# A change to a kernel

A Trainium2 kernel in Tile. Each change is traced through the code before it is run; then its result is given, and at the end why.

## The inputs

From the reference program:

~~~python
D_MODEL = 1024
BATCH = 1
SEQ = 256
DEPTH = 2
PLE_DIM = 256
D_FF = 2816
D_RNN = D_MODEL
RNN_BLOCKS = 16
RNN_BW = D_RNN // RNN_BLOCKS
CONV_W = 4
RG_C = 8.0
N_HEADS = 8
HEAD_DIM = 128
D_ATTN = N_HEADS * HEAD_DIM
Q_BLOCK = 128
N_IN = 2 * D_RNN + 3 * D_ATTN + N_HEADS + 2 * D_MODEL
EPS = 1e-6
GRID_W = 64
CTX_LEN = 256
A_HEADS = 4
A_KV_HEADS = 2
B_HEADS = 4
B_KV_HEADS = 2
Q_WIDTH = (A_HEADS + B_HEADS) * HEAD_DIM
KV_WIDTH = 2 * (A_KV_HEADS + B_KV_HEADS) * HEAD_DIM
BLOCK = 128
WINDOW = 128
ROPE_THETA = 10000.0
FNET_GROUPS = 4
CONV_W_2 = 3
N_MOD = 6
N_ATTN_LAYERS = (DEPTH + 1) // 2
N_FOURIER_LAYERS = DEPTH // 2
F32 = jnp.float32
_drawn_inputs = setup_inputs
def setup_inputs(seed=0):
    out = dict(first_inputs(seed))
    for name, value in second_inputs(seed + 1).items():
        if name != "x":
            out[name + "_2"] = value
    return out
def setup_inputs(seed=0):
    import zlib
    import numpy as np
    out = dict(_drawn_inputs(seed))
    spreads = {}
    factors = {'merge_b': 8.0,
     'rg_ba': 8.0,
     'rg_bx': 8.0,
     'q_norm': 6.101,
     'k_norm': 6.807,
     'ple_norm': 4.831,
     'ple_b_gate': 8.0,
     'norm_g_2': 3.253,
     'q_norm_g_2': 8.0,
     'k_norm_g_2': 8.0,
     'sink_2': 64.0,
     'ffn_conv_b_2': 5.802}
    for name, (base, spread) in spreads.items():
        noise = np.random.default_rng([zlib.crc32(name.encode()), seed]).standard_normal(out[name].shape)
        drawn = base * np.exp(spread * noise) if base else spread * noise
        out[name] = __import__('jax').numpy.asarray(drawn.astype(out[name].dtype))
    for name, factor in factors.items():
        out[name] = (out[name] * factor).astype(out[name].dtype)
    return out
~~~

## The kernel

This version passes the check below. Parts that the changes do not touch are left out, as marked.

~~~python
import math
from contextlib import ExitStack
import numpy as np
import concourse.bass as bass
import concourse.tile as tile
from concourse import mybir
from concourse.masks import make_identity
F32 = mybir.dt.float32
F32R = mybir.dt.float32r
I32 = mybir.dt.int32
AF = mybir.ActivationFunctionType
ALU = mybir.AluOpType
PSUM = bass.MemoryType.PSUM
P = 128
S = 256
D = 1024
DFF = 2816
NH = 8
HD = 128
CTX = 256
EPS = 1e-6
BIG = 3.0e38
N_UNITS = 610
N_MOD_UNITS = 224
ROWS = ["ffn1_norm", "mix_norm", "ffn2_norm", "ple_norm", "ple_b_gate"]
ROW_FINAL = 10
SLOTS = {"a": 22, "r": 9, "y": 8, "g": 4, "t": 4, "row": 4, "bg": 2, "bg2": 2, "xn": 4}
BANKS = {"ps": 3, "acc": 4, "bg": 1}
UNIT = 1024
N_W, N_SPLIT = 3, 5
TAIL = 4
C_MB, C_CW, C_CB, C_BA, C_BX, C_LAM, C_FB, C_QG, C_KG = 0, 16, 48, 56, 64, 72, 80, 81, 82
C_L1 = 83
C_FCW, C_FCB = 2 * C_L1, 2 * C_L1 + 132
C_L2 = 176
C_C = 2 * C_L1 + 2 * C_L2
C_CC = C_C + 8
N_COLS = C_CC + 8
class Kernel:
    def __init__(self, tc, A, out):
        self.tc, self.nc, self.A, self.out = tc, tc.nc, A, out
        self.specs, self.mod_specs = [], []
        self.uid = 0
    def nm(self, s):
        self.uid += 1
        return f"{s}_{self.uid}"
    def t(self, tag, shape, dt=F32, bufs=1):
        return self.pool.tile(shape, dt, tag=tag, name=self.nm(tag), bufs=bufs)
    def m2(self, tag, dt=F32):
        return self.t(tag, [P, 512], dt, SLOTS[tag])
    def sm(self, n, dt=F32):
        return self.t("sm" + self.stream, [P, 16], dt, 12)[:, :n]
    def ps(self, tag="ps"):
        return self.psp.tile([P, 512], F32, tag=tag, name=self.nm(tag), bufs=BANKS[tag])
    def raw_unit(self, spec):
        i = len(self.specs)
        self.specs.append(spec)
        w = self.t("w", [P, UNIT], F32, N_W)
        self.nc.sync.dma_start(w, self.A["W"][i])
        return w
    def split(self, w):
        wh = self.t("wh", [P, UNIT], F32R, N_SPLIT)
        self.nc.scalar.copy(wh, w)
        wl = self.t("wl", [P, UNIT], F32R, N_SPLIT)
        self.nc.vector.tensor_tensor(wl, w, wh.bitcast(F32), ALU.subtract)
        return wh, wl
    def unit(self, name, layer, r0, nk, c0, ncol):
        wh, wl = self.split(self.raw_unit((name, layer, r0, nk, c0, ncol)))
        return (
            wh.rearrange("p (k c) -> p k c", k=nk),
            wl.rearrange("p (k c) -> p k c", k=nk),
        )
    def units_a(self, name, layer, c0):
        return [self.unit(name, layer, 256 * j, 2, c0, 512) for j in range(4)]
    def units_b(self, name, layer, c0):
        return [self.unit(name, layer, 0, 8, c0 + P * j, P) for j in range(2)]
    def unit_c(self, name, layer, kc):
        wh, wl = self.unit(name, layer, P * kc, 1, 0, D)
        return wh[:, 0], wl[:, 0]
    def mm3(self, ps, ah, al, bh, bl, start, stop):
        mm = self.nc.tensor.matmul
        mm(ps, ah, bh, start=start, stop=False)
        mm(ps, ah, bl, start=False, stop=False)
        mm(ps, al, bh, start=False, stop=stop)
    def group_a(self, xT, t, us):
        xh, xl = xT
        ps = self.ps()
        tk = slice(t * P, t * P + P)
        for kc in range(8):
            wh, wl = us[kc // 2]
            self.mm3(ps, xh[:, kc, tk], xl[:, kc, tk], wh[:, kc % 2], wl[:, kc % 2], kc == 0, kc == 7)
        return ps
    def group_a2(self, xT, us):
        xh, xl = xT
        ps = [self.ps(), self.ps()]
        for kc in range(8):
            wh, wl = us[kc // 2]
            for t in range(2):
                tk = slice(t * P, t * P + P)
                self.mm3(ps[t], xh[:, kc, tk], xl[:, kc, tk], wh[:, kc % 2], wl[:, kc % 2], kc == 0, kc == 7)
        return ps
    def group_b(self, xT, u):
        ps = self.ps()
        for j in range(2):
            wh, wl = u[j]
            for kc in range(8):
                xh, xl = xT(kc)
                self.mm3(ps[:, j * S : j * S + S], wh[:, kc], wl[:, kc], xh, xl, kc == 0, kc == 7)
        return ps
    def outer_c(self, name, layer, pieces, after, tail=TAIL):
        n = len(pieces)
        acc = [[self.ps("acc"), self.ps("acc")] for _ in range(2)]
        us = {}
        def step(kc, t):
            if kc not in us:
                us[kc] = self.unit_c(name, layer, kc)
            wh, wl = us[kc]
            ph, pl = pieces[kc]
            tk = slice(t * P, t * P + P)
            for hf in range(2):
                c = slice(hf * 512, hf * 512 + 512)
                self.mm3(acc[t][hf], ph[:, tk], pl[:, tk], wh[:, c], wl[:, c],
                         kc == 0, kc == n - 1)
        tail = min(tail, n)
        for kc in range(n - tail):
            step(kc, 0)
            step(kc, 1)
        for t in range(2):
            for kc in range(n - tail, n):
                step(kc, t)
            after(t, acc[t])
    def hi_lo(self, src, hi, lo, eng=None):
        self.nc.scalar.copy(hi, src)
        (eng or self.nc.vector).tensor_tensor(lo, src, hi.bitcast(F32), ALU.subtract)
    def rsqrt(self, v, n):
        nc = self.nc
        i, y, vm, t = self.sm(n, I32), self.sm(n), self.sm(n), self.sm(n)
        nc.vector.tensor_scalar(i, v.bitcast(I32), 1, None, ALU.logical_shift_right)
        nc.vector.tensor_scalar(y.bitcast(I32), i, -1, 0x5F3759DF, ALU.mult, ALU.add)
        nc.vector.tensor_scalar(vm, v, -0.5, None, ALU.mult)
        for _ in range(3):
            if n == 1:
                nc.vector.scalar_tensor_tensor(t, y, y, vm, ALU.mult, ALU.mult)
            else:
                nc.vector.tensor_tensor(t, y, y, ALU.mult)
                nc.vector.tensor_tensor(t, t, vm, ALU.mult)
            nc.vector.scalar_tensor_tensor(y, t, 1.5, y, ALU.add, ALU.mult)
        return y
    def rstd2(self, halves, junk):
        nc = self.nc
        s, v = self.sm(2), self.sm(1)
        for j in range(2):
            nc.scalar.activation(junk[j], halves[j], AF.Square, accum_out=s[:, j : j + 1])
        nc.vector.tensor_tensor(v, s[:, 0:1], s[:, 1:2], ALU.add)
        nc.vector.tensor_scalar(v, v, 1.0 / D, EPS, ALU.mult, ALU.add)
        return self.rsqrt(v, 1)
    def head_rstd(self, ps, nh):
        nc = self.nc
        s, v = self.sm(nh), self.sm(nh)
        for h in range(nh):
            junk = self.t("jk", [P, HD], F32, 2)
            nc.scalar.activation(junk, ps[:, h * HD : h * HD + HD], AF.Square, accum_out=s[:, h : h + 1])
        nc.vector.tensor_scalar(v, s, 1.0 / HD, EPS, ALU.mult, ALU.add)
        return self.rsqrt(v, nh)
    def row(self, src, tag="row"):
        r = [self.m2(tag), self.m2(tag)]
        for j in range(2):
            self.nc.sync.dma_start(r[j], src[:, j * 512 : j * 512 + 512].to_broadcast([P, 512]))
        return r
    def prow(self, name, layer):
        k = ROW_FINAL if layer is None else 2 * ROWS.index(name) + layer
        return self.row(self.A["rows"][k : k + 1, :])
    def normed(self, x, g, sh=None):
        nc = self.nc
        xn = [self.m2("xn"), self.m2("xn")]
        r = self.rstd2(x, xn)
        for j in range(2):
            nc.vector.scalar_tensor_tensor(xn[j], x[j], r, g[j], ALU.mult, ALU.mult)
            if sh is not None:
                nc.vector.tensor_tensor(xn[j], xn[j], sh[j], ALU.add)
        return xn
    def transpose4(self, src, tag="ps"):
        ps = self.ps(tag)
        for c in range(4):
            self.nc.tensor.transpose(ps[:, c * P : c * P + P], src[:, c * P : c * P + P], self.ident)
        return ps
    def to_xT(self, xn, xT, t):
        for j in range(2):
            ps = self.transpose4(xn[j], "acc")
            o = (slice(None), slice(4 * j, 4 * j + 4), slice(t * P, t * P + P))
            self.hi_lo(ps.rearrange("p (k c) -> p k c", k=4), xT[0][o], xT[1][o])
    def new_xT(self):
        return [self.t(f"xT{i}", [P, 8, S], F32R, 1) for i in range(2)]
    def norm_T(self, g, sh=None):
        xT = self.new_xT()
        def tile_(t):
            self.to_xT(self.normed(self.x[t], g, sh), xT, t)
        return xT, tile_
    def add_scaled(self, f):
        def up(t, acc):
            for hf in range(2):
                x = self.x[t][hf]
                self.nc.vector.scalar_tensor_tensor(x, acc[hf], f, x, ALU.mult, ALU.add)
        return up
    def ffn_up(self, name, layer, xT, act, nxt=lambda: None):
        nc = self.nc
        pieces = {}
        ug = self.units_a(name, layer, 0)
        uu = self.units_a(name, layer, DFF)
        sides = []
        for us in (ug, uu):
            pT = [self.ps("acc"), self.ps("acc")]
            pair = self.group_a2(xT, us) if us is uu else None
            for t in range(2):
                ps = pair[t] if pair else self.group_a(xT, t, us)
                a = self.m2("r")
                nc.scalar.copy(a, ps)
                for c in range(4):
                    o = (c % 2) * S + t * P
                    nc.tensor.transpose(pT[c // 2][:, o : o + P], a[:, c * P : c * P + P], self.ident)
            sides.append(pT)
        for j in range(2):
            pieces[2 * j], pieces[2 * j + 1] = act(sides[0][j], sides[1][j], 2 * j)
        xf = lambda kc: (xT[0][:, kc], xT[1][:, kc])
        for c in range(4, 22, 2):
            g = self.group_b(xf, self.units_b(name, layer, c * P))
            u = self.group_b(xf, self.units_b(name, layer, DFF + c * P))
            pieces[c], pieces[c + 1] = act(g, u, c)
        return [pieces[c] for c in range(22)]
    def parts(self, h, tag, eng=None):
        hi, lo = self.m2(tag, F32R), self.m2(tag, F32R)
        self.hi_lo(h, hi, lo, eng)
        return [(hi[:, j * S : j * S + S], lo[:, j * S : j * S + S]) for j in range(2)]
    def swiglu(self, g, u, c):
        nc = self.nc
        s = self.m2("r")
        nc.scalar.activation(s, g, AF.Silu)
        h = self.m2("r")
        nc.vector.tensor_tensor(h, s, u, ALU.mult)
        return self.parts(h, "a", nc.gpsimd)
    def col(self, k, n=1):
        return self.cols[:, k : k + n]
    def softplus_neg(self, lam):
        nc = self.nc
        n = lam.shape[1]
        na, e = self.sm(n), self.sm(n)
        nc.vector.scalar_tensor_tensor(na, lam, -1.0, lam, ALU.mult, ALU.min)
        nc.scalar.activation(e, na, AF.Exp)
        lp = self.sm(n)
        self.log1p_half(lp, e, self.sm)
        m = self.sm(n)
        nc.vector.tensor_scalar(m, lam, -1.0, 0.0, ALU.mult, ALU.max)
        nc.vector.scalar_tensor_tensor(lp, lp, 2.0, m, ALU.mult, ALU.add)
        return lp
# ... lines 255 to 268 left out
    def decay(self, layer, xT):
# ... lines 270 to 272 left out
        wh, wl = self.split(w)
        ps = self.ps("bg")
        for kc in range(8):
# ... lines 276 to 288 left out
        ds = self.dsc.tile([8, S], F32, tag="dsc", name=self.nm("dsc"))
# ... lines 290 to 318 left out
    def heads_T(self, src, scale=None):
        nc = self.nc
        ps = self.transpose4(src, "acc")
        o = self.m2("a")
        if scale is None:
            nc.scalar.copy(o, ps)
        else:
            nc.scalar.activation(o, ps, AF.Copy, scale=scale)
        return o
    def mixer(self, layer, xT, after):
# ... lines 329 to 331 left out
        R, A_ = 2048, 5120
# ... lines 333 to 336 left out
        for which, c0 in ((0, R), (1, R + 1024), (2, R + 2048)):
# ... lines 338 to 356 left out
        yT, oT, gates = [], [], []
# ... lines 358 to 365 left out
        def merge_gates(i):
            sig = []
            for w in range(2):
                ps = self.group_b(xf, self.units_b(name, layer, A_ + 8 + 1024 * w + 256 * i))
                m = self.m2("g")
                for j in range(2):
                    sl = slice(j * S, j * S + S)
                    k = base + C_MB + 8 * w + 2 * i + j
                    nc.scalar.activation(m[:, sl], ps[:, sl], AF.Tanh, scale=0.5, bias=self.colh[:, k : k + 1])
                sig.append(m)
            sigs.append(sig)
        merge_gates(0)
        merge_gates(1)
        for i in range(4):
            sig = sigs[i]
            pa = self.group_b(lambda kc: yT[kc], self.units_b("w_rnn_out", layer, 256 * i))
            nc.vector.scalar_tensor_tensor(sig[0], sig[0], 1.0, pa, ALU.add, ALU.mult)
            pb = self.group_b(lambda kc: oT[kc], self.units_b("w_attn_out", layer, 256 * i))
            nc.vector.scalar_tensor_tensor(sig[1], sig[1], 1.0, pb, ALU.add, ALU.mult)
            nc.vector.tensor_tensor(sig[0], sig[0], sig[1], ALU.add)
            mT += self.parts(sig[0], "a")
            if i < 2:
                merge_gates(i + 2)
        self.stream = "n"
        self.outer_c("w_o", layer, mT, after)
    def recurrent(self, layer, xf, b, gates):
        nc = self.nc
        base = C_L1 * layer
        rxc, thr, thi, tv, rg = [], [], [], [], []
        for i in (2 * b, 2 * b + 1):
            ps = self.group_b(xf, self.units_b("w_in", layer, 256 * i))
            m = self.m2("r")
            for j in range(2):
# ... lines 399 to 402 left out
                for k in range(1, 4):
                    nc.vector.scalar_tensor_tensor(o[:, k:], p_[:, : S - k], cw(3 - k), o[:, k:],
                                                   ALU.mult, ALU.add)
            rxc.append(m)
        for gi, (lst, cb) in enumerate(((thr, C_BA), (thi, C_BX))):
            w = self.t("gate", [P, 512], F32, 1)
            nc.sync.dma_start(w, self.A["gates"][layer, gi, b])
            for i in range(2):
                ps = self.ps("bg")
                m = self.m2("r")
                for j in range(2):
                    c = 4 * b + 2 * i + j
                    sl = slice(j * S, j * S + S)
                    nc.tensor.matmul(ps[:, sl], w[:, (2 * i + j) * P : (2 * i + j + 1) * P], rxc[i][:, sl],
                                     start=True, stop=True)
                    nc.scalar.activation(m[:, sl], ps[:, sl], AF.Tanh, scale=0.5,
                                         bias=self.colh[:, base + cb + c : base + cb + c + 1])
                lst.append(m)
        for i in range(2):
            tt, ee = self.m2("r"), thr[i]
            for j in range(2):
                c = 8 * layer + 4 * b + 2 * i + j
                sl = slice(j * S, j * S + S)
                p2, n4 = self.sp2[:, c : c + 1], self.sp4n[:, c : c + 1]
                nc.scalar.activation(tt[:, sl], thr[i][:, sl], AF.Tanh, scale=p2, bias=p2)
# ... lines 428 to 431 left out
            nc.vector.tensor_scalar(thi[i], thi[i], -1.0, 1.0, ALU.mult, ALU.add)
            tv.append(tt)
        for i in range(2):
            ps = self.group_b(xf, self.units_b("w_in", layer, 1024 + 512 * b + 256 * i))
            m = self.m2("r")
            nc.scalar.copy(m, ps)
            rg.append(m)
        return rxc, thi, tv, rg
    def recurrent_end(self, st):
# ... lines 441 to 447 left out
        for i in range(2):
            nc.vector.tensor_tensor(rxc[i], rxc[i], tv[i], ALU.mult)
            for j in range(2):
                sl = slice(j * S, j * S + S)
                nc.vector.tensor_tensor_scan(tv[i][:, sl], a[i][:, sl], rxc[i][:, sl], 0.0, ALU.mult, ALU.add)
            nc.vector.scalar_tensor_tensor(rg[i], tv[i], 0.5, rg[i], ALU.mult, ALU.mult)
            out += self.parts(rg[i], "y", nc.gpsimd)
        return out
    def attend_pair(self, hp, qk, v, mask):
        nc = self.nc
        po = self.ps("acc")
        for hh in range(2):
            h = 2 * hp + hh
            hs = slice((h % 4) * HD, (h % 4) * HD + HD)
            g = 2 * (h // 4)
            pT = self.ps("acc")
            for t in range(2):
                ps = self.ps("acc")
                for kt in range(t + 1):
                    nc.tensor.matmul(ps[:, kt * P : kt * P + P], qk[0][g + t][:, hs], qk[1][g + kt][:, hs],
# ... lines 468 to 476 left out
            nc.tensor.matmul(o[:, P:], v[g + 1][:, hs], pv[:, 2 * P : 3 * P], start=False, stop=True)
        return self.parts(po, "a")
    def softmax(self, ps, mask, init=-BIG):
        nc = self.nc
        n = ps.shape[1]
        e = self.m2("t")[:, :n]
        m, nm, s = self.sm(1), self.sm(1), self.sm(1)
        if mask is None:
            nc.vector.tensor_reduce(nm, ps, mybir.AxisListType.X, ALU.max, negate=True)
            nc.scalar.activation(e, ps, AF.Exp, bias=nm, accum_out=s)
        else:
            nc.vector.tensor_tensor_reduce(e, ps, mask, 1.0, init, ALU.subtract, ALU.max, m)
            nc.vector.tensor_scalar(nm, m, -1.0, None, ALU.mult)
            nc.scalar.activation(e, e, AF.Exp, bias=nm, accum_out=s)
        if not isinstance(init, float):
            es = self.sm(1)
            nc.scalar.activation(es, init, AF.Exp, bias=nm)
            nc.vector.tensor_tensor(s, s, es, ALU.add)
        r = self.sm(1)
        nc.vector.reciprocal(r, s)
        nc.vector.tensor_scalar(e, e, r, None, ALU.mult)
        return e
    def ple_begin(self, layer):
        nc = self.nc
        pt = self.m2("g")
        nc.sync.dma_start(pt, self.A["pT"][layer])
        pp = self.parts(pt, "g")
        us = [self.unit_c("ple_w_proj", layer, k) for k in range(2)]
        res = []
        for t in range(2):
            tk = slice(t * P, t * P + P)
            for hf in range(2):
                c = slice(hf * 512, hf * 512 + 512)
                ps = self.ps("bg")
                for k in range(2):
                    self.mm3(ps, pp[k][0][:, tk], pp[k][1][:, tk], us[k][0][:, c], us[k][1][:, c], k == 0, k == 1)
                o = self.m2("y")
                nc.scalar.copy(o, ps)
                res.append(o)
        return res
    def ple(self, layer, xT, brow, after):
        nc = self.nc
        pp = self.ple_begin(layer)
        for g in range(2):
            us = self.units_a("ple_w_gate", layer, 512 * g)
            for t in range(2):
                ps = self.group_a(xT, t, us)
                th = self.m2("r")
                nc.vector.tensor_tensor(th, ps, brow[g], ALU.add)
                nc.scalar.activation(th, th, AF.Tanh, scale=0.5)
                nc.vector.scalar_tensor_tensor(th, th, 1.0, pp[2 * t + g], ALU.add, ALU.mult)
                x = self.x[t][g]
                nc.vector.scalar_tensor_tensor(x, th, 0.5, x, ALU.mult, ALU.add)
                if g == 1:
                    after(t)
    def mods_group(self, layer, g, sc):
        nc = self.nc
        acc = self.m2("bg")
        for q in range(8):
            i = len(self.mod_specs)
            self.mod_specs.append((layer, q, g))
            w = self.t("wm", [P, 512], F32, 2)
            nc.sync.dma_start(w, self.A["M"][i])
            o = acc if q == 0 else w
            nc.gpsimd.tensor_tensor(o, w, sc[:, q : q + 1].to_broadcast([P, 512]), ALU.mult)
            if q:
                nc.gpsimd.tensor_tensor(acc, acc, w, ALU.add)
        return acc
    def mods_sum(self, acc, dst):
        nc = self.nc
        ah, al = self.m2("bg2", F32R), self.m2("bg2", F32R)
        self.hi_lo(acc, ah, al, nc.gpsimd)
        ps = self.ps("bg")
        nc.tensor.matmul(ps, self.ones_r, ah, start=True, stop=False)
        nc.tensor.matmul(ps, self.ones_r, al, start=False, stop=True)
        o = self.t("gate", [P, 512], F32, 1)[0:1, :]
        nc.scalar.copy(o, ps[0:1, :])
        nc.sync.dma_start(dst, o)
    def mods_rows(self, layer, raw, n, ctx):
# ... lines 556 to 565 left out
        nc.vector.tensor_tensor(m[:, : 8 * n], m[:, : 8 * n], b[:, : 8 * n], ALU.add)
        sl = lambda k: slice(8 * k, 8 * k + 8)
        todo = [(1, 0, True)] + ([] if n == 2 else [(2, 1, False), (4, 2, True), (5, 3, False)])
        for k, gk, one in todo:
            if one:
                nc.vector.scalar_tensor_tensor(m[:, sl(k)], m[:, sl(k)], 1.0, g[:, sl(gk)], ALU.add, ALU.mult)
            else:
                nc.vector.tensor_tensor(m[:, sl(k)], m[:, sl(k)], g[:, sl(gk)], ALU.mult)
        fin = self.dsc.tile([n, D], F32, tag=f"fin{layer}{ctx}", name=self.nm("fin"))
        nc.sync.dma_start(fin.rearrange("r (p j) -> p r j", p=P), m[:, : 8 * n].rearrange("p (r j) -> p r j", j=8))
        return fin
    def mods_plan(self):
        for key, layer, n, sc in (("c", 0, 6, self.sc), ("x", 0, 2, self.scc), ("d", 1, 6, self.sc)):
            raw = self.dsc.tile([n, D], F32, tag=f"raw{key}", name=self.nm("raw"))
            last = None
            for g in range(2 * n + 1):
                if g < 2 * n:
                    acc = self.mods_group(layer, g, sc)
                if last is not None:
                    k = g - 1
                    self.mods_sum(last, raw[k // 2 : k // 2 + 1, (k % 2) * 512 : (k % 2) * 512 + 512])
                last = acc
                yield
            self.fin[key] = self.mods_rows(layer, raw, n, key)
            yield
    def mrow(self, key, k):
        return self.row(self.fin[key][k : k + 1, :], "y")
    def add_normed(self, g):
        nc = self.nc
        def up(t, acc):
            tmp = [self.m2("xn"), self.m2("xn")]
            r = self.rstd2(acc, tmp)
            for hf in range(2):
                nc.vector.scalar_tensor_tensor(tmp[hf], acc[hf], r, g[hf], ALU.mult, ALU.mult)
                x = self.x[t][hf]
                nc.vector.tensor_tensor(x, x, tmp[hf], ALU.add)
        return up
    def rope_tables(self):
        nc = self.nc
# ... lines 605 to 611 left out
        for i in range(2):
            per = []
            both = self.m2("r").rearrange("p (t k d) -> p t k d", t=2, k=2)
            for t in range(2):
                o = both[:, t]
                nc.vector.tensor_tensor(o[:, 0], tab[:, t, 0], gq[:, i], ALU.mult)
                for hf in range(2):
                    nc.vector.tensor_tensor(sw(o[:, 1])[:, :, hf], sw(tab[:, t, 1])[:, :, hf],
                                            sw(gq[:, i])[:, :, 1 - hf], ALU.mult)
                per.append(o)
            out.append(per)
        return out, gq
    def rope(self, out, src, tab, nh):
# ... lines 625 to 630 left out
        v4 = lambda a, k: a.rearrange("p (b k f) -> p b k f", k=2, f=32)[:, :, k]
        for hf in range(2):
            for hd in range(nh):
                c = slice(hd * HD, hd * HD + HD)
                nc.vector.tensor_tensor(v4(tmp[:, c], hf), v4(src[:, c], 1 - hf), v4(tab[:, 1], hf), ALU.mult)
        nc.vector.tensor_tensor(out, out, tmp[:, :n], ALU.add)
    def ctx_T(self):
# ... lines 638 to 640 left out
        for t in range(2):
# ... lines 642 to 645 left out
            for j in range(2):
                hi, lo = self.m2("a", F32R), self.m2("a", F32R)
                self.hi_lo(self.transpose4(xn[j], "bg"), hi, lo)
                hc[t][j] = (hi.rearrange("p (k c) -> p k c", k=4), lo.rearrange("p (k c) -> p k c", k=4))
        return hc
    def group_ctx(self, hc, t, us):
        ps = self.ps()
        for kc in range(8):
            wh, wl = us[kc // 2]
            hi, lo = hc[t][kc // 4]
            self.mm3(ps, hi[:, kc % 4], lo[:, kc % 4], wh[:, kc % 2], wl[:, kc % 2], kc == 0, kc == 7)
        return ps
    def attention2(self, hc, xT, after, norm_tiles):
# ... lines 659 to 664 left out
        for t in range(2):
            m = self.m2("g")
            nc.gpsimd.memset(m, 0.0)
            if t == 0:
                v = m[:, 256 + P :]
                nc.gpsimd.affine_select(v, v, [[-1, P]], ALU.is_ge, BIG, base=0, channel_multiplier=1)
            else:
                v = m[:, 256 : 256 + P]
                nc.gpsimd.affine_select(v, v, [[1, P]], ALU.is_ge, BIG, base=0, channel_multiplier=-1)
            bmask.append(m)
        kT = [[self.m2("a"), self.m2("a")] for _ in range(2)]
        vt = [[None] * 4, [None] * 4]
        def kv(g, ps, kt):
# ... lines 678 to 683 left out
            if g == 0:
                r = self.head_rstd(ps, 2)
                kn = self.m2("t")[:, :256]
                if kt < 2:
                    for h in range(2):
                        c = slice(h * HD, h * HD + HD)
                        nc.vector.scalar_tensor_tensor(k[:, c], ps[:, c], r[:, h : h + 1], gq[:, 1], ALU.mult,
                                                       ALU.mult)
                else:
                    nc.vector.tensor_tensor(
                        kn.rearrange("p (h d) -> p h d", h=2), src.rearrange("p (h d) -> p h d", h=2),
                        r.rearrange("p (h o) -> p h o", o=1).to_broadcast([P, 2, HD]), ALU.mult)
                    self.rope(k, kn, tabs[2][kt - 2], 2)
            elif kt < 2:
                nc.scalar.copy(k, src)
            else:
                kn = self.m2("t")[:, :256]
                nc.scalar.copy(kn, src)
                self.rope(k, kn, tabs[0][kt - 2], 2)
            pT = self.ps("acc")
            for h in range(2):
                nc.tensor.transpose(pT[:, h * P : h * P + P], k[:, h * P : h * P + P], self.ident)
# ... lines 706 to 708 left out
        for g in range(2):
            us = self.units_a(name, 0, 1024 + 512 * g)
            for t in range(2):
                kv(g, self.group_ctx(hc, t, us), t)
            for t in range(2):
                kv(g, self.group_a(xT, t, us), 2 + t)
        qT = [[None] * 2, [None] * 2]
        for g in range(2):
            us = self.units_a(name, 0, 512 * g)
            for t in range(2):
                ps = self.group_a(xT, t, us)
                qn, q = self.m2("t"), self.m2("t")
                if g == 0:
                    r = self.head_rstd(ps, 4)
                    nc.vector.tensor_tensor(
                        qn.rearrange("p (h d) -> p h d", h=4), ps.rearrange("p (h d) -> p h d", h=4),
                        r.rearrange("p (h o) -> p h o", o=1).to_broadcast([P, 4, HD]), ALU.mult)
                else:
                    nc.scalar.copy(qn, ps)
                self.rope(q, qn, tabs[1 - g][t], 4)
                qT[g][t] = self.heads_T(q, HD ** -0.5)
        oT = []
        for g in range(2):
            for hp in range(2):
                po = self.ps("acc")
                for hh in range(2):
                    h = 2 * hp + hh
                    for t in range(2):
                        ps = self.ps("acc")
                        nc.tensor.matmul(ps, qT[g][t][:, h * HD : h * HD + HD], kT[g][hp], start=True, stop=True)
                        if g == 0:
                            e = self.softmax(ps, None)
                        else:
                            e = self.softmax(ps, bmask[t], sink[:, h : h + 1])
                        pT = self.ps("acc")
                        for c in range(4):
                            nc.tensor.transpose(pT[:, c * P : c * P + P], e[:, c * P : c * P + P], self.ident)
                        pv = self.m2("t")
                        nc.scalar.copy(pv, pT)
                        o = po[:, hh * S + t * P : hh * S + t * P + P]
                        for c in range(4):
                            nc.tensor.matmul(o, vt[g][c][:, hp * HD : hp * HD + HD], pv[:, c * P : c * P + P],
                                             start=c == 0, stop=c == 3)
                oT += self.parts(po, "a")
        self.outer_c("attn_w_out", 0, oT, after)
    def fourier(self, rows, after):
        nc = self.nc
        g, sh = rows
        dft = []
        for t in range(2):
            a = self.m2("t")
            nc.sync.dma_start(a, self.A["dft"][t * P : t * P + P, :512])
            b = self.m2("t")
            nc.sync.dma_start(b[:, :256], self.A["dft"][t * P : t * P + P, 512:])
            ah, al, bh, bl = (self.m2("r", F32R) for _ in range(4))
            self.hi_lo(a, ah, al)
            self.hi_lo(b[:, :256], bh[:, :256], bl[:, :256])
            dft.append((ah, al, bh, bl))
        hp = []
        def tile_(t):
            xn = self.normed(self.x[t], g, sh)
            hs = []
            for j in range(2):
                hi, lo = self.m2("a", F32R), self.m2("a", F32R)
                self.hi_lo(xn[j], hi, lo)
                hs.append((hi, lo))
            hp.append(hs)
        def rest():
            fT = []
            uv = []
            for c in range(8):
                ps = self.ps()
                cc = slice((c % 4) * P, (c % 4) * P + P)
                for t in range(2):
                    hi, lo = hp[t][c // 4]
                    self.mm3(ps, hi[:, cc], lo[:, cc], dft[t][0], dft[t][1], t == 0, t == 1)
                uv.append(self.parts(ps, "a"))
            for grp in range(4):
                ps = self.ps()
                for dc in range(2):
                    o = ps[:, dc * S : dc * S + S]
                    cc = slice(dc * P, dc * P + P)
                    for k in range(2):
                        (uh, ul), (vh, vl) = uv[2 * grp + k]
                        ch, cl, sh_, sl_ = dft[k]
                        self.mm3(o, ch[:, cc], cl[:, cc], uh, ul, k == 0, False)
                        self.mm3(o, sh_[:, cc], sl_[:, cc], vh, vl, False, k == 1)
                fT += self.parts(ps, "a")
            self.outer_c("fourier_w_out", 0, fT, after)
        return tile_, rest
    def convglu(self, layer):
        nc = self.nc
        base = C_L2 * layer
        def act(g, u, c):
            res = []
            for side, ps in ((0, g), (22, u)):
                m = self.m2("r")
                for j in range(2):
                    k = side + c + j
                    p_, o = ps[:, j * S : j * S + S], m[:, j * S : j * S + S]
                    cw = lambda i: self.col(base + C_FCW + 44 * i + k)
                    nc.scalar.activation(o, p_, AF.Identity, scale=cw(1), bias=self.col(base + C_FCB + k))
                    nc.vector.scalar_tensor_tensor(o[:, 1:], p_[:, : S - 1], cw(0), o[:, 1:], ALU.mult, ALU.add)
                    nc.vector.scalar_tensor_tensor(o[:, : S - 1], p_[:, 1:], cw(2), o[:, : S - 1], ALU.mult, ALU.add)
                res.append(m)
            s, h = res
            nc.scalar.activation(s, s, AF.Silu)
            nc.vector.tensor_tensor(h, h, s, ALU.mult)
            return self.parts(h, "a", nc.gpsimd)
        return act
    def setup(self, ctx):
        nc, tc = self.nc, self.tc
        self.stream = "n"
        self.pool = ctx.enter_context(tc.tile_pool(name="sb", bufs=1))
        self.psp = ctx.enter_context(tc.tile_pool(name="pp", bufs=1, space=PSUM))
        self.dsc = ctx.enter_context(tc.tile_pool(name="dr", bufs=1, space=bass.MemoryType.DRAM))
        self.x = []
        for t in range(2):
            xt = [self.t(f"x{t}{j}", [P, 512]) for j in range(2)]
            for j in range(2):
                nc.sync.dma_start(xt[j], self.A["x"][t * P : t * P + P, j * 512 : j * 512 + 512])
            self.x.append(xt)
        self.ident = self.t("ident", [P, P])
        make_identity(nc, self.ident)
# ... lines 833 to 843 left out
        for i in range(2):
            b = C_L1 * i
            q = self.t(f"qkg{i}", [P, 1])
            nc.vector.scalar_tensor_tensor(q, self.col(b + C_QG), HD ** -0.5, self.col(b + C_KG), ALU.mult, ALU.mult)
            self.qkg.append(q)
            sp = self.softplus_neg(self.col(b + C_LAM, 8))
            nc.vector.tensor_scalar(self.sp2[:, 8 * i : 8 * i + 8], sp, 2.0, None, ALU.mult)
# ... lines 851 to 856 left out
    def build(self):
        nc = self.nc
        with ExitStack() as ctx:
            self.setup(ctx)
            mods = self.mods_plan()
            def bg(n):
                for _ in range(n):
                    next(mods, None)
            def then(up, tile_):
                def f(t, acc):
                    up(t, acc)
                    tile_(t)
                return f
# ... lines 870 to 873 left out
            for i in range(2):
                h = self.ffn_up("ffn1_w_in", i, xT, self.swiglu)
                bg(5)
                xT, nt = self.norm_T(self.prow("mix_norm", i))
                self.outer_c("ffn1_w_out", i, h, then(half, nt))
                xT2, nt = self.norm_T(self.prow("ffn2_norm", i))
                self.mixer(i, xT, then(half, nt))
                bg(5)
                h = self.ffn_up("ffn2_w_in", i, xT2, self.swiglu)
                bg(5)
                xT, nt = self.norm_T(self.prow("ple_norm", i))
                self.outer_c("ffn2_w_out", i, h, then(half, nt))
                brow = self.prow("ple_b_gate", i)
                if i == 0:
                    xT2, nt = self.norm_T(self.prow("ffn1_norm", 1))
                    self.ple(i, xT, brow, nt)
                    xT = xT2
                else:
                    bg(1000)
                    hc = self.ctx_T()
                    fr = self.prow(None, None)
                    def last(t):
                        y = self.normed(self.x[t], fr)
                        for j in range(2):
                            nc.vector.tensor_copy(self.x[t][j], y[j])
                    self.ple(i, xT, brow, last)
            xT, nt = self.norm_T(self.mrow("c", 1), self.mrow("c", 0))
            g1 = self.mrow("c", 2)
            up = self.add_normed(g1)
            rows2 = {}
            nx = {}
            def begin(key, k):
                nx[key, k] = self.norm_T(self.mrow(key, k + 1), self.mrow(key, k))
            begin2 = self.norm_T(self.mrow("c", 4), self.mrow("c", 3))
            self.attention2(hc, xT, then(up, begin2[1]), nt)
            h = self.ffn_up("ffn_w_up", 0, begin2[0], self.convglu(0))
            up = self.add_normed(self.mrow("c", 5))
            ft, rest = self.fourier((self.mrow("d", 1), self.mrow("d", 0)),
                                    lambda t, acc: fin1(t, acc))
            self.outer_c("ffn_w_down", 0, h, then(up, ft))
            up1 = self.add_normed(self.mrow("d", 2))
            xT, nt = self.norm_T(self.mrow("d", 4), self.mrow("d", 3))
            fin1 = then(up1, nt)
            rest()
            h = self.ffn_up("ffn_w_up", 1, xT, self.convglu(1))
            up = self.add_normed(self.mrow("d", 5))
            def store(t):
                for j in range(2):
                    nc.sync.dma_start(self.out[t * P : t * P + P, j * 512 : j * 512 + 512], self.x[t][j])
            self.outer_c("ffn_w_down", 1, h, then(up, store))
        assert len(self.specs) == N_UNITS, len(self.specs)
        assert len(self.mod_specs) == N_MOD_UNITS, len(self.mod_specs)
WEIGHTS_2 = {
    "attn_w_in": "attn_w_in_2", "attn_w_out": "attn_w_out_2", "fourier_w_out": "fourier_w_out_2",
    "ffn_w_up": "ffn_w_up_2", "ffn_w_down": "ffn_w_down_2",
}
def lay_units(inp, specs):
    W = np.zeros((len(specs), P, UNIT), np.float32)
    for i, sp in enumerate(specs):
        if sp[0] == "f":
            w = inp["w_in"][sp[1]][:, 5120:5128].reshape(8, P, 8).transpose(1, 0, 2)
            W[i].reshape(P, 8, P)[:, :, :8] = w
        else:
            name, layer, r0, nk, c0, ncol = sp
            a = inp[WEIGHTS_2.get(name, name)][layer]
            W[i] = a[r0 : r0 + nk * P, c0 : c0 + ncol].reshape(nk, P, ncol).transpose(1, 0, 2).reshape(P, UNIT)
    return W
def lay_gates(inp):
    G = np.zeros((2, 2, 8, P, P), np.float32)
    for k, nme in enumerate(("rg_wa", "rg_wx")):
        for b in range(16):
            r = (b % 2) * 64
            G[:, k, b // 2, r : r + 64, r : r + 64] = inp[nme][:, b]
    return G.reshape(2, 2, 2, 4, P, P).transpose(0, 1, 2, 4, 3, 5).reshape(2, 2, 2, P, 512)
def lay_mods(inp, specs):
    M = np.empty((len(specs), P, 512), np.float32)
    for i, (layer, q, g) in enumerate(specs):
        M[i] = inp["mod_w_2"][layer][P * q : P * q + P, 512 * g : 512 * g + 512]
    return M
def lay_cols(inp):
    def pack(a):
        return np.asarray(a, np.float32).reshape(-1, P).T
# ... lines 956 to 966 left out
def shape_constants():
    k = np.arange(256)
    ang = 2 * np.pi * (np.outer(k, k) % 256) / 256
    dft = np.concatenate([np.cos(ang), np.sin(ang), -np.sin(ang)], 1) / 16
    nf = HD // 4
    inv = np.float32(10000.0) ** (-np.arange(nf, dtype=np.float32) / np.float32(nf))
# ... lines 973 to 978 left out
    rope = rope.reshape(2, P, 2, P).transpose(1, 0, 2, 3)
    return dft.astype(np.float32), np.ascontiguousarray(rope, dtype=np.float32)
def lay(inputs, k):
    inp = {n: np.asarray(v) for n, v in inputs.items()}
    dft, rope = shape_constants()
    rows = [inp[n] for n in ROWS] + [inp["final_norm"][None]]
    return {
        "W": lay_units(inp, k.specs), "M": lay_mods(inp, k.mod_specs), "gates": lay_gates(inp), "cols": lay_cols(inp),
        "rows": np.concatenate(rows, 0), "x": inp["x"][0], "ctx": inp["ctx_2"][0],
        "pT": inp["p"][:, 0].transpose(0, 2, 1).reshape(2, 2, P, S).transpose(0, 2, 1, 3).reshape(2, P, 512),
        "mod_b": inp["mod_b_2"], "norm_g": inp["norm_g_2"], "q_norm_g": inp["q_norm_g_2"],
        "k_norm_g": inp["k_norm_g_2"], "sink": inp["sink_2"], "dft": dft, "rope": rope,
    }
SHAPES = {
    "W": (N_UNITS, P, UNIT), "gates": (2, 2, 2, P, 512), "M": (N_MOD_UNITS, P, 512), "cols": (P, N_COLS), "rows": (11, D), "x": (S, D),
    "ctx": (CTX, D), "pT": (2, P, 512), "mod_b": (2, 6 * D), "norm_g": (2, 4, D), "q_norm_g": (1, HD),
    "k_norm_g": (1, HD), "sink": (1, 4), "dft": (S, 768), "rope": (P, 2, 2, P),
}
def program():
    import concourse.bacc as bacc
    nc = bacc.Bacc("TRN2", target_bir_lowering=False, num_devices=1)
    A = {n: nc.dram_tensor(f"in_{n}", s, F32, kind="ExternalInput").ap() for n, s in SHAPES.items()}
    out = nc.dram_tensor("out_0", (S, D), F32, kind="ExternalOutput").ap()
    with tile.TileContext(nc) as tc:
        k = Kernel(tc, A, out)
        k.build()
    return nc, k
def kernel(**inputs):
    from concourse.bass_utils import run_bass_kernel_spmd
    nc, k = program()
    arrays = {f"in_{n}": np.ascontiguousarray(a) for n, a in lay(inputs, k).items()}
    r = run_bass_kernel_spmd(nc, [arrays], core_ids=[0])
    return r.results[0]["out_0"].reshape(1, S, D)
~~~

## The check

Each version is built for the chip and then run in the instruction-level simulator with its race detector on. The run must end, and the outputs must be finite and agree with the reference within bounds. A version can fail by a data race, a semaphore race, a deadlock, NaN or inf, wrong values, a read of memory that it has not written, or a refusal by the build. The simulator fills memory that was never written with NaN and refuses most reads of bytes that still belong to an earlier tile. Tile gives a tile its slot at its first write; tiles of one tag take their slots in the order in which the code first writes them, while other ready work may be reordered; a deadlock over slots is found when the kernel is built.

## Change 1, to the kernel above

~~~diff
--- before.py
+++ after.py
@@ -74,9 +74,12 @@
         return [self.unit(name, layer, 256 * j, 2, c0, 512) for j in range(4)]
     def units_b(self, name, layer, c0):
         return [self.unit(name, layer, 0, 8, c0 + P * j, P) for j in range(2)]
-    def unit_c(self, name, layer, kc):
-        wh, wl = self.unit(name, layer, P * kc, 1, 0, D)
-        return wh[:, 0], wl[:, 0]
+    def unit_c(self, name, layer, kc, tag=None):
+        w = self.raw_unit((name, layer, P * kc, 1, 0, D))
+        if tag is None:
+            wh, wl = self.split(w)
+            return [(wh[:, c : c + 512], wl[:, c : c + 512]) for c in (0, 512)]
+        return [self.hi_lo(w[:, c : c + 512], self.m2(tag, F32R), self.m2(tag, F32R)) for c in (0, 512)]
     def mm3(self, ps, ah, al, bh, bl, start, stop):
         mm = self.nc.tensor.matmul
         mm(ps, ah, bh, start=start, stop=False)
@@ -107,31 +110,31 @@
                 xh, xl = xT(kc)
                 self.mm3(ps[:, j * S : j * S + S], wh[:, kc], wl[:, kc], xh, xl, kc == 0, kc == 7)
         return ps
-    def outer_c(self, name, layer, pieces, after, tail=TAIL):
+    def outer_c(self, name, layer, pieces, after, spare=("r", "r", "t")):
         n = len(pieces)
         acc = [[self.ps("acc"), self.ps("acc")] for _ in range(2)]
-        us = {}
-        def step(kc, t):
-            if kc not in us:
-                us[kc] = self.unit_c(name, layer, kc)
-            wh, wl = us[kc]
-            ph, pl = pieces[kc]
+        tail = min(TAIL + len(spare), n)
+        def step(i, t, w):
+            ph, pl = pieces[i]
             tk = slice(t * P, t * P + P)
             for hf in range(2):
-                c = slice(hf * 512, hf * 512 + 512)
-                self.mm3(acc[t][hf], ph[:, tk], pl[:, tk], wh[:, c], wl[:, c],
-                         kc == 0, kc == n - 1)
-        tail = min(tail, n)
-        for kc in range(n - tail):
-            step(kc, 0)
-            step(kc, 1)
+                self.mm3(acc[t][hf], ph[:, tk], pl[:, tk], *w[hf], i == 0, i == n - 1)
+        for i in range(n - tail):
+            w = self.unit_c(name, layer, i)
+            step(i, 0, w)
+            step(i, 1, w)
+        us = {}
         for t in range(2):
-            for kc in range(n - tail, n):
-                step(kc, t)
+            for i in range(n - tail, n):
+                if t == 0:
+                    k = i - (n - tail) - TAIL
+                    us[i] = self.unit_c(name, layer, i, spare[k] if k >= 0 else None)
+                step(i, t, us[i])
             after(t, acc[t])
     def hi_lo(self, src, hi, lo, eng=None):
         self.nc.scalar.copy(hi, src)
         (eng or self.nc.vector).tensor_tensor(lo, src, hi.bitcast(F32), ALU.subtract)
+        return hi, lo
     def rsqrt(self, v, n):
         nc = self.nc
         i, y, vm, t = self.sm(n, I32), self.sm(n), self.sm(n), self.sm(n)
@@ -506,10 +509,9 @@
         for t in range(2):
             tk = slice(t * P, t * P + P)
             for hf in range(2):
-                c = slice(hf * 512, hf * 512 + 512)
                 ps = self.ps("bg")
                 for k in range(2):
-                    self.mm3(ps, pp[k][0][:, tk], pp[k][1][:, tk], us[k][0][:, c], us[k][1][:, c], k == 0, k == 1)
+                    self.mm3(ps, pp[k][0][:, tk], pp[k][1][:, tk], *us[k][hf], k == 0, k == 1)
                 o = self.m2("y")
                 nc.scalar.copy(o, ps)
                 res.append(o)
@@ -750,7 +752,7 @@
                             nc.tensor.matmul(o, vt[g][c][:, hp * HD : hp * HD + HD], pv[:, c * P : c * P + P],
                                              start=c == 0, stop=c == 3)
                 oT += self.parts(po, "a")
-        self.outer_c("attn_w_out", 0, oT, after)
+        self.outer_c("attn_w_out", 0, oT, after, ("r", "r", "t", "g"))
     def fourier(self, rows, after):
         nc = self.nc
         g, sh = rows
@@ -776,13 +778,15 @@
         def rest():
             fT = []
             uv = []
-            for c in range(8):
-                ps = self.ps()
-                cc = slice((c % 4) * P, (c % 4) * P + P)
+            for c0 in (0, 3, 6):
+                chunks = range(c0, min(c0 + 3, 8))
+                ps = {c: self.ps() for c in chunks}
                 for t in range(2):
-                    hi, lo = hp[t][c // 4]
-                    self.mm3(ps, hi[:, cc], lo[:, cc], dft[t][0], dft[t][1], t == 0, t == 1)
-                uv.append(self.parts(ps, "a"))
+                    for c in chunks:
+                        cc = slice((c % 4) * P, (c % 4) * P + P)
+                        hi, lo = hp[t][c // 4]
+                        self.mm3(ps[c], hi[:, cc], lo[:, cc], dft[t][0], dft[t][1], t == 0, t == 1)
+                uv += [self.parts(ps[c], "a") for c in chunks]
             for grp in range(4):
                 ps = self.ps()
                 for dc in range(2):
@@ -794,7 +798,7 @@
                         self.mm3(o, ch[:, cc], cl[:, cc], uh, ul, k == 0, False)
                         self.mm3(o, sh_[:, cc], sl_[:, cc], vh, vl, False, k == 1)
                 fT += self.parts(ps, "a")
-            self.outer_c("fourier_w_out", 0, fT, after)
+            self.outer_c("fourier_w_out", 0, fT, after, ("t", "g"))
         return tile_, rest
     def convglu(self, layer):
         nc = self.nc
@@ -910,7 +914,7 @@
             up = self.add_normed(self.mrow("c", 5))
             ft, rest = self.fourier((self.mrow("d", 1), self.mrow("d", 0)),
                                     lambda t, acc: fin1(t, acc))
-            self.outer_c("ffn_w_down", 0, h, then(up, ft))
+            self.outer_c("ffn_w_down", 0, h, then(up, ft), ("t", "g"))
             up1 = self.add_normed(self.mrow("d", 2))
             xT, nt = self.norm_T(self.mrow("d", 4), self.mrow("d", 3))
             fin1 = then(up1, nt)
@@ -920,7 +924,7 @@
             def store(t):
                 for j in range(2):
                     nc.sync.dma_start(self.out[t * P : t * P + P, j * 512 : j * 512 + 512], self.x[t][j])
-            self.outer_c("ffn_w_down", 1, h, then(up, store))
+            self.outer_c("ffn_w_down", 1, h, then(up, store), ("r", "r", "t", "g"))
         assert len(self.specs) == N_UNITS, len(self.specs)
         assert len(self.mod_specs) == N_MOD_UNITS, len(self.mod_specs)
 WEIGHTS_2 = {
~~~

### Trace

1. The diff, hunk by hunk.
 - `unit_c` gains `tag`. With `None` it returns two `(wh, wl)` column halves from tags `wh`/`wl`. With a tag it calls `hi_lo` into four `[P,512]` F32R tiles of that tag.
 - `outer_c` replaces `tail` with `spare`. The tail becomes `min(TAIL + len(spare), n)`, and units past the first four of the tail go to the spare tags `r`, `t`, `g`.
 - `hi_lo` returns `hi, lo`.
 - `ple_begin` indexes `*us[k][hf]`.
 - `attn_w_out` passes `("r","r","t","g")`; `fourier_w_out` and `ffn_w_down` 0 pass `("t","g")`; `ffn_w_down` 1 passes `("r","r","t","g")`.
 - `rest` runs chunks in threes over the three `ps` banks, `t` outermost.

2. `unit_c`, shapes and values. `raw_unit((name, layer, P * kc, 1, 0, D))` appends the same spec as before. `lay_units` with nk=1 lays rows r0..r0+127 and columns 0..1023 flat, so `w[:, c : c + 512]` for c=0 and 512 are the halves that `[:, 0]` and slice `c` used to give. In the tagged branch the arguments evaluate hi first, then lo; `hi_lo` writes hi by `nc.scalar.copy` and lo by a subtraction on VectorE, all SBUF, both outputs F32R. The pair arrives through the new `return hi, lo`. In `mm3(..., *w[hf], i == 0, i == n - 1)` the star fills bh and bl, then start and stop. The `ple_begin` call fills the same positions. Operands and unit order match, so 610 specs remain.

3. Index runs. n=22, default spare: tail 7, main loop i=0..14, tail i=15..21, k = i-15-4 = -4..2; i=18 gives k=-1 (`None`), i=19 `"r"`, i=20 `"r"`, i=21 `"t"`. Mixer, n=8: tail 7, main loop i=0 only, k=-4..2. Attention, n=8: tail 8, no main trip, k = i-4 = -4..3, last `"g"`. `fourier_w_out`, n=8: tail 6, k=-4..1. `ffn_w_down` 1, n=22: tail 8, main loop i=0..13, k=-4..3. No index leaves `spare`. `us[i]` is made at t=0 and read at t=1. Each bank gets start once at i=0 and stop once at i=n-1.

4. `wh`/`wl` slots: can the tail starve them? Four tail units hold four of five slots until t=1; the main-loop units come before them in code, and their reads finish in code order. `after(0, ...)` makes no unit. The later spares use only `w` (3 slots) and free it after their `hi_lo`. Closed by `spare[k] if k >= 0 else None`.

5. Spare tags: is a slot held by something whose reader comes after the hold? Two `r` units take 8 of 9, `t` 4 of 4, `g` 4 of 4, held until the t=1 steps. Between them runs only `after(0)`: `add_scaled` or `add_normed` (xn, sm), `normed` (xn, sm), `to_xT` (acc, xT), or `ft` (xn, `a`), or `store`. None asks for r, t or g. Cycle excluded on that side.

6. Holders on entry.
 - FFN1 and FFN2: `swiglu` tiles in r are last read by `parts(h, "a", nc.gpsimd)`, before `outer_c` in code.
 - `w_o`: the `sig` tiles in g are not asked for there; the t tiles of softmax are read in the attention before.
 - Attention: the two r tiles `both` serve `rope`, last called for q; `bmask` in g serves `softmax`; `e` and `pv` in t feed PE before `parts(po, "a")`.
 - `ffn_w_down` 0: `dft` holds 8 of 9 r until `rest`. This is the dangerous one, since an r spare would wait on `rest`, which comes later. The call passes `("t", "g")`, so r is untouched; `a` and `b` in t are finished by their `hi_lo`.
 - `fourier_w_out`: `dft` is still near its end, and again no r is used.
 - `ffn_w_down` 1: `dft` is last read in `rest`, so r frees before `convglu(1)`.
 Parts of decay, mixer, attention2, attend_pair, rope_tables and mods_rows are left out; a tile there held across `outer_c` cannot be seen, and the printed lines show none.

7. Attention with an empty main loop: is `acc[1]` affected? Slots come at first write, so the acc order is now acc[0][0], acc[0][1], two transposes of `to_xT`, then acc[1][0], acc[1][1]. With 4 banks, the transposes take the other two. They need xn from `normed`, which needs x from `up(0)`, which needs acc[0], which needs all eight units but not acc[1]. acc[1] then takes banks freed when `add_normed` has read acc[0]. The transposes' banks free once `hi_lo` has written `begin2`'s xT, whose single slot was last read by the q `group_a` calls. y rows: `begin2` needs c,4 and c,3; with c,1, c,0 and c,2 that makes 10 tiles for 8 slots, and the first four are for the norm `nt` passed to attention as `norm_tiles`; their use is unprinted but ordered as before. No edge leads from after(0) to t=1, so no cycle.

8. The other calls write acc[1] in the main loop: the mixer at i=0, `fourier_w_out` at i=0 and 1. Then all four acc banks are held, and the transposes of after(0) take banks that `up(0)` frees. Same shape as before.

9. `a` slots with a longer tail. `ffn_w_down` 0: h fills 22 slots; the main loop of 16 pieces frees 16, and `ft(0)` needs 4 before the t=1 tail. 16 ≥ 4 closes it. `ft(1)` comes after t=1. For attention the 8 pieces of oT stay longer, but `begin2` takes no `a`.

10. `rest`. hp holds 8 `a` slots. Group c=0,1,2: three `ps` banks, t=0 starts each, t=1 stops each; each chunk owns a whole bank, so by the Trainium skill's PSUM page a first matmul's clearing of written-bits stays inside its own bank. `parts` adds 6 slots: 14. Group 3,4,5: banks are reused after the earlier `parts`; `hi, lo = hp[t][c // 4]` gives half 0 for c=3 and 1 for 4,5; another 6 gives 20 at most, and after c=3 hp half 0 frees 4. Group 6,7: 16 uv + 4 hp = 20 of 22. Is uv order kept? `uv += [... for c in chunks]` runs 0..7, so `uv[2 * grp + k]` is unchanged. fT adds 2 per group while each group frees 4 uv slots.

11. Early PE work in `rest`: the t=0 matmuls may hold all three `ps` banks while waiting on hp[1]. hp[1] comes from `ft(1)`, fed by acc[1] and xn, with no `ps` demand between. No cycle.

12. Space: no tag, slot count or shape grows; `m2` gives `[P,512]` of 4-byte elements in both dtypes. `t` and `g` now mix F32R with F32 as `r` and `g` already did (`pp = self.parts(pt, "g")`).

13. Weighing. No fault followed from any step. The riskiest new access is the r spare held over after(0) beside the `dft` tiles; it closes at `then(up, ft), ("t", "g")`. Next is acc[1] in attention, closed by `add_normed` freeing acc[0] independently of t=1. The remaining doubt is an unprinted holder of t or g. The forecast is that the version should pass.

Verdict before the run: it passes the check (chance of passing: 89 in 100).

### Result

The version passed the check.

## Why change 1 passed

A near version deadlocked:

~~~text
DeadlockException: Deadlock detected!
Tile y_3852_19336 (needed by I-19338, InstDMACopy from kernel.py::171) is waiting for a slot of tag 'y' of pool 'sb' (bufs=8); all of that tag's slots are held by y_3714_18764, y_3715_18765, y_3716_18768, y_3717_18769, y_3718_18772, y_3719_18773, y_3850_19332, y_3851_19333.
Tile r_3792_19107 (needed by I-19109, InstTensorTensor from kernel.py::136) is waiting for a slot of tag 'r' of pool 'sb' (bufs=9); all of that tag's slots are held by r_3722_18780, r_3723_18781, r_3724_18782, r_3725_18783, r_3728_18792, r_3729_18793, r_3730_18794, r_3731_18795, r_3791_19106.
[cut]
~~~

From that version to this one:

~~~diff
--- before.py
+++ after.py
@@ -915,5 +915,5 @@
             ft, rest = self.fourier((self.mrow("d", 1), self.mrow("d", 0)),
                                     lambda t, acc: fin1(t, acc))
-            self.outer_c("ffn_w_down", 0, h, then(up, ft), ("r", "r", "t", "g"))
+            self.outer_c("ffn_w_down", 0, h, then(up, ft), ("t", "g"))
             up1 = self.add_normed(self.mrow("d", 2))
             xT, nt = self.norm_T(self.mrow("d", 4), self.mrow("d", 3))
~~~

The place most easily broken is `ffn_w_down` 0. Before its `outer_c`, `self.fourier(...)` fills eight `r` tiles with `ah, al, bh, bl` for two tiles. They are last read by matmuls in `rest()`, which runs after that `outer_c`. `SLOTS` gives `r` nine slots. One spare unit needs four, since `unit_c` makes hi and lo for two halves. The line that keeps it right is `self.outer_c("ffn_w_down", 0, h, then(up, ft), ("t", "g"))`: `t` is free because `a` and `b` are finished by their `hi_lo`, and `g` has no printed holder there.

The near version passed `("r", "r", "t", "g")` at exactly this line. Its message shows r_3722 to r_3725 and r_3728 to r_3731, likely the eight `dft` tiles (the gap of two fits the second pair of `t` tiles), plus r_3791. The waiting r_3792, needed by an InstTensorTensor, is then the lo half of the first `r` spare. It needs a slot that only `rest()` frees, while `rest()` needs `hp`, built by `ft` from sums that need this unit. The `y` wait is likely a consequence: rows held for `up`, `ft` and `up1` block the next row load. The rule comes from the code's slot counts and from the message.

On a chip. No chip run of this version is shown, and a pass in the simulator leaves that open.

The trace in hindsight. Step 6 decided it, with the count in step 5: `dft` holds 8 of 9 `r` slots until `rest`, so an `r` spare there would wait on later work, and `("t", "g")` avoids it. The near run confirms this. One sentence is false: step 7 ends "No edge leads from after(0) to t=1", yet its own text has `acc[1]` wait for banks that `add_normed`, in `after(0)`, frees. What is absent is an edge from t=1 back to `after(0)`, so its finding of no cycle stands. The recounts hold: tails of 7, 8 and 6; ten `y` tiles for eight slots in step 7; 16 freed against 4 needed in step 9; at most 20 of 22 `a` slots in step 10. Steps 6 and 7 rested partly on left-out lines of decay, mixer, attend_pair, attention2, rope_tables and mods_rows; the pass settles the doubt about an unseen holder of `t` or `g`, in this version and in the simulator's build.

To carry over. When a change parks operands in slots of another tag, count at each call site the tiles of that tag still awaiting a later reader, and check whether that reader depends on the parked operands.
